# A change to a kernel

A Trainium2 kernel in raw Bass. Each change is traced through the code before it is run; then its result is given, and at the end why.

## The inputs

From the reference program:

~~~python
D_MODEL = 2048
BATCH = 1
SEQ = 256
DEPTH = 1
CHUNK = 64
EPS = 1e-6
GLA_HEADS = 4
GLA_WIDTH = D_MODEL // 2
GLA_DV = GLA_WIDTH // GLA_HEADS
GLA_DK = GLA_DV // 2
GLA_QK = GLA_HEADS * GLA_DK
GLA_GATE_RANK = 16
GLA_TAU = 16.0
MLSTM_HEADS = 4
MLSTM_WIDTH = D_MODEL - GLA_WIDTH
MLSTM_DV = MLSTM_WIDTH // MLSTM_HEADS
MLSTM_DK = MLSTM_DV // 2
MLSTM_QK = MLSTM_HEADS * MLSTM_DK
CONV_WIDTH = 4
IN_SPLITS = (GLA_QK, GLA_QK, GLA_WIDTH, GLA_WIDTH, GLA_GATE_RANK,
             MLSTM_QK, MLSTM_QK, MLSTM_WIDTH, MLSTM_WIDTH, MLSTM_HEADS, MLSTM_HEADS)
IN_COLS = sum(IN_SPLITS)
PEER_HEADS = 8
N_KEYS = 128
N_EXPERTS = N_KEYS * N_KEYS
PEER_QDIM = 256
PEER_TOPK = 16
PEER_BLOCK = 128
PLE_DIM = 256
kernel_name = "hybrid_gla_mlstm_peer_ple"
_drawn_inputs = setup_inputs
def setup_inputs(seed: int = 0) -> dict:
    key = jax.random.key(seed)
    ks = jax.random.split(key, 24)
    f32 = jnp.float32
    def nrm(k, shape, scale):
        return jax.random.normal(k, shape, f32) * scale
    def gain(k, shape):
        return 1.0 + 0.02 * jax.random.normal(k, shape, f32)
    return {
        "x": nrm(ks[0], (BATCH, SEQ, D_MODEL), 1.0),
        "p": nrm(ks[1], (DEPTH, BATCH, SEQ, PLE_DIM), 1.0),
        "norm_mix": gain(ks[2], (DEPTH, D_MODEL)),
        "w_in": nrm(ks[3], (DEPTH, D_MODEL, IN_COLS), D_MODEL ** -0.5),
        "gla_gate_up": nrm(ks[4], (DEPTH, GLA_GATE_RANK, GLA_QK), GLA_GATE_RANK ** -0.5),
        "gla_gate_bias": nrm(ks[5], (DEPTH, GLA_QK), 0.1),
        "gla_norm": gain(ks[6], (DEPTH, GLA_WIDTH)),
        "mlstm_conv_w": nrm(ks[7], (DEPTH, CONV_WIDTH, 2 * MLSTM_QK), CONV_WIDTH ** -0.5),
        "mlstm_conv_b": nrm(ks[8], (DEPTH, 2 * MLSTM_QK), 0.02),
        "mlstm_igate_bias": nrm(ks[9], (DEPTH, MLSTM_HEADS), 0.1),
        "mlstm_fgate_bias": 3.0 + 3.0 * jax.random.uniform(ks[10], (DEPTH, MLSTM_HEADS), f32),
        "mlstm_norm": gain(ks[11], (DEPTH, MLSTM_WIDTH)),
        "w_out": nrm(ks[12], (DEPTH, GLA_WIDTH + MLSTM_WIDTH, D_MODEL), (GLA_WIDTH + MLSTM_WIDTH) ** -0.5),
        "norm_ffn": gain(ks[13], (DEPTH, D_MODEL)),
        "peer_query": nrm(ks[14], (DEPTH, D_MODEL, PEER_HEADS * PEER_QDIM), D_MODEL ** -0.5),
        "peer_sub_keys": nrm(ks[15], (DEPTH, PEER_HEADS, 2, N_KEYS, PEER_QDIM // 2), (PEER_QDIM // 2) ** -0.5),
        "peer_u": nrm(ks[16], (DEPTH, N_EXPERTS, D_MODEL), D_MODEL ** -0.5),
        "peer_v": nrm(ks[17], (DEPTH, N_EXPERTS, D_MODEL), 0.5),
        "norm_ple": gain(ks[18], (DEPTH, D_MODEL)),
        "w_ple": nrm(ks[19], (DEPTH, PLE_DIM, D_MODEL), PLE_DIM ** -0.5),
        "w_ple_gate": nrm(ks[20], (DEPTH, D_MODEL, D_MODEL), D_MODEL ** -0.5),
        "norm_final": gain(ks[21], (D_MODEL,)),
    }
def setup_inputs(seed=0):
    import zlib
    import numpy as np
    out = dict(_drawn_inputs(seed))
    spreads = {}
    factors = {'gla_norm': 24.06,
     'mlstm_conv_b': 3.103,
     'mlstm_igate_bias': 64.0,
     'mlstm_norm': 26.463,
     'norm_ple': 200.0,
     'norm_final': 21.194,
     'norm_ffn': 9.271}
    for name, (base, spread) in spreads.items():
        noise = np.random.default_rng([zlib.crc32(name.encode()), seed]).standard_normal(out[name].shape)
        drawn = base * np.exp(spread * noise) if base else spread * noise
        out[name] = __import__('jax').numpy.asarray(drawn.astype(out[name].dtype))
    for name, factor in factors.items():
        out[name] = (out[name] * factor).astype(out[name].dtype)
    return out
~~~

## The kernel

This version passes the check below. Parts that the changes do not touch are left out, as marked.

~~~python
from contextlib import ExitStack
import concourse.bass as bass
from concourse import mybir
F32 = mybir.dt.float32
F32R = mybir.dt.float32r
BF16 = mybir.dt.bfloat16
I32 = mybir.dt.int32
U32 = mybir.dt.uint32
U8 = mybir.dt.uint8
ALU = mybir.AluOpType
ACT = mybir.ActivationFunctionType
AXX = mybir.AxisListType.X
P = 128
def build(nc, x, p, norm_mix, w_in, gate_up, gate_bias, gla_norm, conv_w, conv_b, ig_bias, fg_bias,
          mlstm_norm, w_out, norm_ffn, peer_query, sub_keys, peer_u, peer_v, norm_ple, w_ple,
          w_ple_gate, norm_final, out):
    _, S, D = x.shape
    NB = S // P
    KT = D // P
    CW = 512
    NQ = 4
    KQ = KT // NQ
# ... lines 23 to 30 left out
    CONV = conv_w.shape[1]
    PH, NK = sub_keys.shape[1], sub_keys.shape[3]
    TOPK = 16
    G = NB * PH
    PLE = p.shape[3]
    LEVELS = P.bit_length() - 1
    DEEP = 4
# ... lines 38 to 43 left out
    NA = (GLR + GATES - C2) // CW
    ND = D // CW
    gB, gG = NA, NA + ND
# ... lines 47 to 50 left out
    with ctx:
        KB = 1024
        def at(name, shape, dt, off):
            return nc.alloc_sbuf_tensor_at(name, shape, dt, offset=off)
        base, top = 16512, 229344
        used = [base]
        def next_to(name, shape, dt):
# ... lines 58 to 61 left out
            t = at(name, shape, dt, used[0])
            used[0] += (size + 31) // 32 * 32
            return t
# ... lines 65 to 80 stand in the diff
        NPAR = 4 * KT + 4 + CONV * 8 + 8
        par = next_to("par", [P, NPAR], F32)
        mask = next_to("mask", [P, LEVELS + 1, P], U8)
        cbias = next_to("cbias", [P, P], F32)
        zero16 = next_to("zero16", [P, CW], BF16)
        diag = next_to("diag", [P, DEEP, P], F32)
        stat = next_to("stat", [P, 64], F32)
        nwt = next_to("nwt", [P, 8], F32)
        scope = used[0]
        pM, pG, pP, pF, pB, pC, pCB = 0, KT, 2 * KT, 3 * KT, 4 * KT, 4 * KT + 4, 4 * KT + 4 + 8 * CONV
# ... lines 91 to 98 left out
        tfp = next_to("tfp", [P, 2, KT // 2, P], F32)
# ... lines 100 to 123 left out
        off_tq = used[0]
        t_q = next_to("t_q", [P, KT, S], F32)
        wple = at("wple", [P, PLE // P, D], F32, off_tq)
# ... lines 127 to 132 stand in the diff
        hn = u_ring[:, 2:4, :]
        off_qt = used[0]
        qt = next_to("qt", [P, 4, S], F32)
        pin = at("pin", [P, NB, PLE], F32, off_qt)
        pt = at("pt", [P, PLE // P, S], F32, off_qt + 2 * KB)
# ... lines 138 to 153 left out
        idxu = next_to("idxu", [P, 2, TOPK], U32)
        idxv = next_to("idxv", [P, 2, TOPK], U32)
# ... lines 156 to 159 left out
        wgt = next_to("wgt", [P, TOPK], F32)
        tick = next_to("tick", [P, 2 * TOPK + 8], F32)
# ... lines 162 to 166 left out
        acc = [pair("acc0"), pair("acc1")]
        mix = [pair("mix0"), pair("mix1")]
# ... lines 169 to 172 left out
        keys_in, nffn_in, nfin_in, p_in, wple_in = (sem(n) for n in ("keys_in", "nffn_in", "nfin_in", "p_in", "wple_in"))
        raw_in = [sem(f"raw_in{q}") for q in range(NQ)]
        hi_done, lo_done, slice_used = sem("hi_done"), sem("lo_done"), sem("slice_used")
# ... lines 176 to 179 left out
        tf_ready, thi_done, tlo_done = sem("tf_ready"), sem("thi_done"), sem("tlo_done")
        ssq_ready, var_ready, sqrt_ready = sem("ssq_ready"), sem("var_ready"), sem("sqrt_ready")
        src_ready = sem("src_ready")
# ... lines 183 to 195 left out
        score_ready, score_taken = sem("score_ready"), sem("score_taken")
        rs_ready = sem("rs_ready")
        xn2_ready, h_ready, h_chunk = sem("xn2_ready"), sem("h_ready"), sem("h_chunk")
        idx_ready, idx_taken, idx_moved = sem("idx_ready"), sem("idx_taken"), sem("idx_moved")
        u_in = [sem(f"u_in{i}") for i in range(DEEP)]
        v_in = [sem(f"v_in{i}") for i in range(DEEP)]
        v_free_dve = sem("v_free_dve")
        u_free, v_free = sem("u_free"), sem("v_free")
        top_ready, gelu_ready, w_ready, diag_ready = sem("top_ready"), sem("gelu_ready"), sem("w_ready"), sem("diag_ready")
        exp_ready = sem("exp_ready")
        peer_ready, peer_taken = sem("peer_ready"), sem("peer_taken")
        pt_ready, ple_ready, gate_ready, gate_last = sem("pt_ready"), sem("ple_ready"), sem("gate_ready"), sem("gate_last")
# ... lines 208 to 214 left out
        names += ["pt"] + [f"pl{c}" for c in range(ND)] + [f"tG{i}" for i in range(4)]
        M = {n: i for i, n in enumerate(names)}
# ... lines 217 to 222 stand in the diff
        def free_sem(name):
            return mix_free[M[name] % 2]
        def take_mix(pe, name):
            m = M[name]
            if m >= n_before_peer and m < n_before_peer + 2:
                pe.wait_ge(peer_taken, 1)
            elif m >= 2:
                pe.wait_ge(mix_free[m % 2], m // 2)
# ... lines 231 to 233 left out
        def src_blocks(phase):
            return {"A": h, "B": y, "G": h}[phase]
        def part(t, phase, i):
# ... lines 237 to 254 stand in the diff
            return acc[1][:, (hh % 2) * CW:(hh % 2 + 1) * CW]
        def qt_of(hh):
            return qt[:, 2 * (hh % 2):2 * (hh % 2) + 2, :]
        with nc.Block() as block:
            @block.sync
            def _(sp):
                for b in range(NB):
                    sp.dma_start(h[:, b, :], x[0, b * P:(b + 1) * P, :]).then_inc(x_in[b], 16)
                sp.wait_ge(par_in, 16 * 8)
                sp.wait_ge(wsm_in, 32)
                def stream(w, g0, n, col0):
                    quarter = slices(w)
                    def chunk(g, col):
                        for q in range(NQ):
                            if not (isinstance(g, int) and g == 0):
                                sp.wait_ge(lo_done, g * NQ + q - NQ + 1)
# ... lines 271 to 283 left out
                def query_slice_used(c, q):
                    if q == NQ - 1:
                        sp.wait_ge(q_ready, 2 * c + 2)
                    else:
                        sp.wait_ge(q_used, c * (NQ - 1) + q + 1)
                quarter = slices(peer_query[0])
                for c in range(ND):
                    for q in range(NQ):
                        if c == 0:
                            sp.wait_ge(lo_done, (gG - 1) * NQ + q + 1)
                        else:
                            query_slice_used(c - 1, q)
                        sp.dma_start(raw[:, q, :, :], quarter[q][:, :, c * CW:(c + 1) * CW]).then_inc(raw_in[q], 16)
# ... lines 297 to 303 stand in the diff
                sp.dma_start(nrow[:, :], norm_final.partition_broadcast(P)).then_inc(nfin_in, 16)
                stream(w_ple_gate[0], gG + 1, ND - 1, CW)
                for b in range(NB):
                    sp.wait_ge(out_ready[b], 1)
                    sp.dma_start(out[0, b * P:(b + 1) * P, :], hn[:, b, :]).then_inc(out_done, 16)
                sp.wait_ge(out_done, 16 * NB)
            @block.gpsimd
            def _(pool):
                nc.gpsimd.memset(ident[:, :], 0.0)
                pool.drain()
                nc.gpsimd.affine_select(out=ident[:, :], in_=ident[:, :], compare_op=ALU.not_equal, fill=1.0,
                                        base=0, pattern=[[-1, P]], channel_multiplier=1)
# ... lines 316 to 323 left out
                nc.gpsimd.affine_select(out=cbias[:, :], in_=cbias[:, :], compare_op=ALU.is_ge, fill=BIG,
                                        base=0, pattern=[[1, P]], channel_multiplier=-1)
                nc.gpsimd.affine_select(out=sel[:, :, :], in_=sel[:, :, :], compare_op=ALU.not_equal, fill=1.0,
                                        base=0, pattern=[[-1, H], [0, P]], channel_multiplier=1)
                pool.drain().then_inc(const_ready, 1)
                pool.wait_ge(tlo_done, 8)
# ... lines 330 to 333 left out
                nc.gpsimd.tensor_copy(i16[:, :], ti[:, 0, :]).then_inc(const_ready, 1)
                u_rows, v_rows = peer_u[0], peer_v[0]
# ... lines 336 to 342 stand in the diff
                        nc.gpsimd.tensor_copy(idxv[:, e, :], idxu[:, 1 - e, :]).then_inc(idx_moved, 1)
                    if up:
                        pool.wait_ge(idx_ready, g + 1)
                        tock(1)
                        nc.gpsimd.tensor_copy(idxu[:, e, :], idxn[:, :]).then_inc(idx_taken, 1)
                        pool.wait_ge(idx_taken, g + 1)
                        tock(2)
# ... lines 350 to 357 stand in the diff
                            pool.wait_ge(u_free, g * TOPK + k + 1)
                            nc.gpsimd.tensor_tensor(tick[:, 2 * k:2 * k + 1], tick[:, 2 * TOPK + 4:2 * TOPK + 5], tick[:, 2 * TOPK + 5:2 * TOPK + 6], ALU.add)
                            nc.gpsimd.indirect_dma_start(
                                u_ring[:, k % DEEP, :], None, u_rows,
# ... lines 362 to 373 stand in the diff
                                bass.IndirectOffsetOnAxis(idxv[:, e, k:k + 1], 0)).then_inc(v_in[k % DEEP], 16)
                nc.gpsimd.memset(tick[:, :], 0.0)
# ... lines 376 to 388 stand in the diff
                    act.activation(junk, src, ACT.Square, accum_out=stat[:, 2 * phase_no + b:2 * phase_no + b + 1]).then_inc(ssq_ready, 1)
                def rms_sqrt(n, lo, hi):
                    act.wait_ge(var_ready, n)
                    act.activation(stat[:, 16 + lo:16 + hi], stat[:, 8 + lo:8 + hi], ACT.Sqrt).then_inc(sqrt_ready, 1)
                def t_hi_part(phase, items=range(4)):
                    no = PH_NO[phase]
                    for i in items:
                        act.wait_ge(tf_ready, 4 * no + i + 1)
                        act.activation(part(tokens_of(phase)[0], phase, i), staged(phase, i), ACT.Copy).then_inc(thi_done, 1)
# ... lines 398 to 413 stand in the diff
                rows(pG, gla_norm.rearrange("a (k p) -> (a k) p", p=P), KT // 2)
                rows(pG + KT // 2, mlstm_norm.rearrange("a (k p) -> (a k) p", p=P), KT // 2)
                rows(pP, norm_ple.rearrange("a (k p) -> (a k) p", p=P), KT)
# ... lines 417 to 479 left out
                def act_slot(s):
# ... lines 481 to 485 left out
                    if s in (18, 19):
                        act.drain()
                        act.wait_ge(const_ready, 1)
                        for c in range((s - 18) * H, (s - 17) * H):
                            ins = act.activation(conv[:, c, :], cin[:, c, 0:S], ACT.Identity, bias=par[:, pCB + c:pCB + c + 1],
                                                 scale=par[:, pC + c:pC + c + 1])
# ... lines 492 to 534 left out
                def softmax_top(g):
                    act.wait_ge(top_ready, g + 1)
                    act.activation(ex[:, :], topc[:, :], ACT.Exp, bias=esm[:, 0:1], accum_out=esm[:, 1:2]).then_inc(exp_ready, 1)
                def gelu_of(g):
                    act.wait_ge(u_free, DEEP + TOPK * (g + 1))
                    act.activation(act_a[:, :], dots[:, :], ACT.Gelu_apprx_tanh).then_inc(gelu_ready, 1)
                def diags(g, picks=range(TOPK)):
                    if picks[0] == 0:
                        act.wait_ge(w_ready, g + 1)
                    for k in picks:
                        act.wait_ge(v_free, g * TOPK + k + 1)
                        act.activation(diag[:, k % DEEP, :], ident[:, :], ACT.Copy, scale=wgt[:, k:k + 1]).then_inc(diag_ready, 1)
                def take_ple(c):
                    wait_mix(act, f"pl{c}")
                    act.activation(ple_tile(c), mix_of(f"pl{c}")[:, :].rearrange("p (b n) -> p b n", b=NB), ACT.Copy).then_inc(free_sem(f"pl{c}"), 1)
# ... lines 550 to 553 left out
                gelu_of(0)
                for g in range(1, 1 + PH - EARLY):
                    softmax_top(g)
# ... lines 557 to 585 stand in the diff
                        act.wait_ge(h_ready, 2 * NB + c - 1)
                    act.wait_ge(slice_used, NQ * (gG + c + 1))
                    for b in range(NB):
                        ins = act.activation(gt[:, c % 2, b, :], acc_view(gG + c)[:, b, :], ACT.Sigmoid, scale=stat[:, 20 + b:21 + b])
                    ins.then_inc(acc_free[(gG + c) % 2], 1)
# ... lines 591 to 600 stand in the diff
                            rms_sqrt(4, 4, 6)
                        if q == 1 and g == gG + 1:
# ... lines 603 to 608 left out
                act.wait_ge(slice_used, NQ * (gG + ND))
                for b in range(NB):
                    act.activation(gt[:, (ND - 1) % 2, b, :], acc_view(gG + ND - 1)[:, b, :], ACT.Sigmoid,
                                   scale=stat[:, 20 + b:21 + b]).then_inc(gate_last, 1)
# ... lines 613 to 619 left out
            def _(dve):
# ... lines 621 to 638 left out
                def t_scale(phase, gain, i):
                    name = f"t{phase}{i}"
                    dve.drain()
                    wait_mix(dve, name)
                    dst = staged(phase, i)
                    n, w = dst.shape[1], dst.shape[2]
                    first = gain + (4 * i if phase == "Q" else 8 * item(phase, i)[1])
                    w_done = tq_ready if phase == "Q" else tf_ready
                    V.tensor_tensor(dst, mix_of(name)[:, :].rearrange("p (k t) -> p k t", t=w),
                                    par[:, first:first + n].unsqueeze(2).to_broadcast([P, n, w]), ALU.mult).then_inc(free_sem(name), 1)
                    dve.drain().then_inc(w_done, 1)
                def t_lo_part(phase, i):
                    dve.wait_ge(thi_done, 4 * PH_NO[phase] + i + 1)
                    hi, lo = tokens_of(phase)
                    V.tensor_tensor(part(lo, phase, i), staged(phase, i), part(hi, phase, i).bitcast(F32),
                                    ALU.subtract).then_inc(tlo_done, 1)
# ... lines 655 to 664 stand in the diff
                dve.drain().then_inc(v_free, DEEP)
                wait_mix(dve, "par")
                V.tensor_copy(par[:, :], mix_of("par")[:, 0:NPAR]).then_inc(free_sem("par"), 1)
                dve.drain()
                for b in range(NB):
                    rms_scale(b + 1, b + 1, b, b + 1)
                    V.tensor_scalar(diag[:, b, :], ident[:, :], stat[:, 16 + b:17 + b], None, ALU.mult).then_inc(src_ready, 1)
# ... lines 672 to 976 left out
                def current_top(g):
                    V.tensor_copy(topc[:, :], cv[:, :])
                    V.tensor_scalar(esm[:, 0:1], cv[:, 0:1], -1.0, None, ALU.mult)
                    dve.drain().then_inc(top_ready, 1)
                def products(g, b, picks=range(TOPK), select=None):
                    for k in picks:
                        dve.wait_ge(u_in[k % DEEP], 16 * (TOPK // DEEP) * g + 16 * (k // DEEP + 1))
                        V.tensor_tensor_reduce(out=u_ring[:, k % DEEP, :], in0=u_ring[:, k % DEEP, :], in1=xn2[:, b, :],
                                               scale=1.0, scalar=0.0, op0=ALU.mult, op1=ALU.add,
                                               accum_out=dots[:, k:k + 1]).then_inc(u_free, 1)
                        if select is not None and k < STAGES:
                            top_k_stage(select, k)
                def weights(g):
                    dve.wait_ge(exp_ready, g + 1)
                    V.reciprocal(esm[:, 2:3], esm[:, 1:2])
                    dve.drain()
                    dve.wait_ge(gelu_ready, g + 1)
                    V.scalar_tensor_tensor(wgt[:, :], ex[:, :], esm[:, 2:3], act_a[:, :], ALU.mult, ALU.mult).then_inc(w_ready, 1)
# ... lines 995 to 1019 left out
                def add_half(b, pairs, i):
# ... lines 1021 to 1023 left out
                    dve.drain().then_inc(src_ready, 1)
                def one_group(g, b, more=()):
# ... lines 1026 to 1029 left out
                        take_scores(hh)
                    weights(g)
                one_group(1, 0, (4, 5))
# ... lines 1033 to 1077 stand in the diff
                    cols = slice(c * CW, (c + 1) * CW)
                    if c == 0:
                        dve.wait_ge(nfin_in, 16)
                    dve.drain()
                    V.tensor_tensor(hn[:, :, cols], h[:, :, cols], nrow[:, cols].unsqueeze(1).to_broadcast([P, NB, CW]), ALU.mult)
                def add_ple(c):
# ... lines 1084 to 1087 left out
                    dve.drain()
                    hv = h[:, :, c * CW:(c + 1) * CW]
# ... lines 1090 to 1096 stand in the diff
                            dve.drain().then_inc(rs_ready, 1)
                        if q == 2 and g > gG:
                            add_ple(g - gG - 1)
                            gain_of(g - gG - 1)
                cols = slice((ND - 1) * CW, D)
                for b in range(NB):
# ... lines 1103 to 1106 left out
                    V.tensor_tensor(h[:, b, cols], h[:, b, cols], gb, ALU.add).then_inc(h_ready, 1)
# ... lines 1108 to 1115 left out
            def _(pe):
                T = nc.tensor
                def transposes(phase, items=range(4)):
                    src = src_blocks(phase)
                    for i in items:
# ... lines 1121 to 1127 stand in the diff
                            if phase == "A":
                                ins = T.matmul(o, src[:, b, kt * P:(kt + 1) * P], diag[:, b, :], start=True, stop=True)
                            else:
                                ins = T.transpose(o, src[:, b, kt * P:(kt + 1) * P], ident[:, :])
                        ins.then_inc(mix_ready, 1)
# ... lines 1133 to 1152 stand in the diff
                        for c in range(CW // P):
                            for n, (w, a) in enumerate(((w_hi, t_hi), (w_hi, t_lo), (w_lo, t_hi))):
                                ins = T.matmul(acc[set_no][:, c * S:(c + 1) * S], w[:, s_slot, k, c * P:(c + 1) * P], a[:, kt, :],
                                               start=(kt == 0 and n == 0 and c % 2 == 0), stop=(kt == KT - 1 and n == 2),
                                               skip_group_check=True)
                    ins.then_inc(slice_used, 1)
# ... lines 1159 to 1165 stand in the diff
                pe.wait_ge(par_in, 16 * 8)
                T.transpose(mix_of("par")[:, 0:NPAR], stack[:, :], ident[0:NPAR, 0:NPAR]).then_inc(mix_ready, 1)
                transposes("A")
                pe.wait_ge(tlo_done, 2)
# ... lines 1170 to 1342 left out
                for b, pairs in enumerate((mix, acc)):
                    if b == 1:
                        pe.wait_ge(score_taken, PH)
                    if b == 0:
                        for i in range(2):
                            last = max(m for m in range(n_before_peer) if m % 2 == i)
                            pe.wait_ge(mix_free[i], last // 2 + 1)
# ... lines 1350 to 1358 stand in the diff
                                               v_ring[:, k % DEEP, j * CW:(j + 1) * CW], start=False, stop=False, skip_group_check=True)
                            ins.then_inc(v_free, 1)
                            if between is not None:
                                between(k)
                    def query_between(g):
                        def between(k):
                            if g < PH - EARLY:
                                query(EARLY + g, (k,))
                            if g > 0 and k == 1:
                                scores(EARLY + g - 1)
                        return between
# ... lines 1370 to 1376 stand in the diff
                        pe.wait_ge(p_in, 16)
                        for bb in range(NB):
                            for k in range(PLE // P):
# ... lines 1380 to 1386 stand in the diff
                                pe.wait_ge(wple_in, 16)
                            for bb in range(NB):
                                for k in range(PLE // P):
# ... lines 1390 to 1420 stand in the diff
def kernel(**inputs):
    import numpy as _np
# ... lines 1423 to 1436 left out
~~~

## The check

Each version is built for the chip and then run in the instruction-level simulator with its race detector on. The run must end, and the outputs must be finite and agree with the reference within bounds. A version can fail by a data race, a semaphore race, a deadlock, NaN or inf, wrong values, a read of memory that it has not written, or a refusal by the build. The simulator fills memory that was never written with NaN and refuses most reads of bytes that still belong to an earlier tile.

## Change 1, to the kernel above

~~~diff
--- before.py
+++ after.py
@@ -65,16 +65,14 @@
         h = next_to("h", [P, NB, D], F32)
         t_hi = next_to("t_hi", [P, KT, S], F32R)
         t_lo = next_to("t_lo", [P, KT, S], F32R)
-        w_hi_gate = at("w_hi_gate", [P, 2, KQ, CW], F32R, base + 16 * KB)
-        w_lo_gate = at("w_lo_gate", [P, 2, KQ, CW], F32R, base + 32 * KB)
+        t_hi_gate = at("t_hi_gate", [P, KT, S], F32R, base + 16 * KB)
+        t_lo_gate = at("t_lo_gate", [P, KT, S], F32R, base + 32 * KB)
         sc = at("sc", [P, G, 2 * NK], F32, base + 16 * KB)
         raw = next_to("raw", [P, NQ, KQ, CW], F32)
         off_w = used[0]
         w_hi = next_to("w_hi", [P, 2, KQ, CW], F32R)
         w_lo = next_to("w_lo", [P, 2, KQ, CW], F32R)
         v_ring = at("v_ring", [P, DEEP, D], F32, off_w)
-        t_hi_gate = at("t_hi_gate", [P, KT, S], F32R, off_w)
-        t_lo_gate = at("t_lo_gate", [P, KT, S], F32R, off_w + 16 * KB)
         conv = at("conv", [P, 2 * H, S], F32, used[0])
         nrow = next_to("nrow", [P, D], F32)
         ident = next_to("ident", [P, P], F32)
@@ -127,6 +125,10 @@
         off_u = used[0]
         u_ring = next_to("u_ring", [P, DEEP, D], F32)
         keys = at("keys", [P, 2 * PH, P], F32, off_u)
+        gate_at = [off_tq, off_w, off_w + 16 * KB]
+        wg_hi = [at(f"wg_hi{i}", [P, KQ, CW], F32R, o) for i, o in enumerate(gate_at)]
+        wg_lo = [at(f"wg_lo{i}", [P, KQ, CW], F32R, o + 8 * KB) for i, o in enumerate(gate_at)]
+        tfp_gate = at("tfp_gate", [P, 2, KT // 2, P], F32, scope + 8 * KB)
         gt = at("gt", [P, 2, NB, CW], F32, off_u)
         ple01 = at("ple01", [P, 2, NB, CW], F32, scope)
         junk_g = [xn2[:, 1, :], u_ring[:, 1, :]]
@@ -217,6 +219,8 @@
         def ple_tile(c):
             return (ple01 if c < 2 else ple23)[:, c % 2, :, :]
         def mix_of(name):
+            if name in ("tG2", "tG3"):
+                return acc[int(name[-1]) - 2]
             return mix[M[name] % 2]
         def wait_mix(eng, name):
             eng.wait_ge(mix_ready, M[name] + 1)
@@ -237,18 +241,22 @@
             b, kh = item(phase, i)
             return t[:, kh * 8:kh * 8 + 8, b * P:(b + 1) * P]
         def staged(phase, i):
-            return t_q[:, 4 * i:4 * i + 4, :] if phase == "Q" else tfp[:, i % 2, :, :]
-        dve_picks = range(DEEP - 1, TOPK, DEEP)
-        pe_picks = [k for k in range(TOPK) if k not in dve_picks]
-        def free_before(k):
-            return DEEP + (G - 1) * TOPK + pe_picks.index(k - DEEP) + 1
+            return t_q[:, 4 * i:4 * i + 4, :] if phase == "Q" else (tfp_gate if phase == "G" else tfp)[:, i % 2, :, :]
+        dve_picks = range(1, TOPK, 2)
+        pe_picks = range(0, TOPK, 2)
+        last_rows = [(False, 0), (False, 1), (True, 0), (False, 2), (True, 1), (False, 3), (True, 2), (False, 4),
+                     (True, 3), (False, 5), (True, 4), (False, 6), (True, 5), (True, 6), (True, 7), (False, 7)]
         L0 = 11
         PH_NO = {"A": 0, "B": 1, "G": 2}
         EARLY = 6
         def tokens_of(phase):
             return (t_hi_gate, t_lo_gate) if phase == "G" else (t_hi, t_lo)
-        def weights_of(s):
-            return (w_hi_gate, w_lo_gate) if s >= NQ * gG else (w_hi, w_lo)
+        def high_of(s):
+            return wg_hi[s % 3][:, :, :] if s >= NQ * gG else w_hi[:, s % 2, :, :]
+        def low_of(s):
+            return wg_lo[s % 3][:, :, :] if s >= NQ * gG else w_lo[:, s % 2, :, :]
+        def acc_of(g):
+            return (mix + acc)[g - gG] if g >= gG else acc[g % 2]
         def q_bank(hh):
             return acc[0][:, (hh % 2) * CW:(hh % 2 + 1) * CW]
         def score_bank(hh):
@@ -297,7 +305,7 @@
                 quarter = slices(w_ple_gate[0])
                 for q in range(NQ):
                     if q == NQ // 2:
-                        sp.wait_ge(v_in[DEEP - 1], 16 * (TOPK // DEEP) * G)
+                        sp.wait_ge(v_in[DEEP - 1], 16 * ((TOPK // DEEP) * (G - 1) + len(pe_picks) // DEEP))
                     query_slice_used(ND - 1, q)
                     sp.dma_start(raw[:, q, :, :], quarter[q][:, :, 0:CW]).then_inc(raw_in[q], 16)
                 sp.wait_ge(xn2_ready, NB)
@@ -336,7 +344,7 @@
                 def tock(i):
                     c = 2 * TOPK + i
                     nc.gpsimd.tensor_tensor(tick[:, c:c + 1], tick[:, c + 4:c + 5], tick[:, c + 4:c + 5], ALU.add)
-                def step(g, e, up, down, lead=0, last=False):
+                def step(g, e, up, down, lead=0):
                     if down:
                         pool.wait_ge(idx_taken, g)
                         tock(0)
@@ -350,8 +358,6 @@
                     if down:
                         pool.wait_ge(idx_moved, g)
                         tock(3)
-                    if lead:
-                        pool.dma_start(wple[:, :, :], w_ple[0].rearrange("(k p) n -> p k n", p=P)).then_inc(wple_in, 16)
                     for i in range(TOPK + lead):
                         if up and i < TOPK:
                             k = i
@@ -362,12 +368,7 @@
                                 bass.IndirectOffsetOnAxis(idxu[:, e, k:k + 1], 0)).then_inc(u_in[k % DEEP], 16)
                         if down and i >= lead:
                             k = i - lead
-                            if not last or k < DEEP:
-                                pool.wait_ge(v_free, (g - 1) * TOPK + k + 1)
-                            elif k in dve_picks:
-                                pool.wait_ge(v_free_dve, k // DEEP)
-                            else:
-                                pool.wait_ge(v_free, free_before(k))
+                            pool.wait_ge(v_free, (g - 1) * TOPK + k + 1)
                             nc.gpsimd.tensor_tensor(tick[:, 2 * k + 1:2 * k + 2], tick[:, 2 * TOPK + 4:2 * TOPK + 5], tick[:, 2 * TOPK + 5:2 * TOPK + 6], ALU.add)
                             nc.gpsimd.indirect_dma_start(
                                 v_ring[:, k % DEEP, :], None, v_rows,
@@ -376,13 +377,35 @@
                 pool.drain()
                 step(0, 0, True, False)
                 step(1, 1, True, True)
-                with pool.Fori(2, G - 2, 2) as g:
+                with pool.Fori(2, PH, 2) as g:
                     step(g, 0, True, True)
                     step(g + 1, 1, True, True)
+                pool.wait_ge(score_ready, PH)
                 pool.dma_start(pin[:, :, :], p[0, 0].rearrange("(b q) n -> q b n", q=P)).then_inc(p_in, 16)
+                pool.dma_start(wple[:, :, :], w_ple[0].rearrange("(k p) n -> p k n", p=P)).then_inc(wple_in, 16)
+                with pool.Fori(PH, G - 2, 2) as g:
+                    step(g, 0, True, True)
+                    step(g + 1, 1, True, True)
                 step(G - 2, 0, True, True)
                 step(G - 1, 1, True, True, lead=2)
-                step(G, 0, False, True, last=True)
+                pool.wait_ge(idx_taken, G)
+                tock(0)
+                nc.gpsimd.tensor_copy(idxv[:, 0, :], idxu[:, 1, :]).then_inc(idx_moved, 1)
+                pool.wait_ge(idx_moved, G)
+                tock(3)
+                for for_pe, j in last_rows:
+                    k = (pe_picks if for_pe else dve_picks)[j]
+                    if for_pe:
+                        pool.wait_ge(v_free, (G - 1) * TOPK + j + 1)
+                    elif j < DEEP:
+                        pool.wait_ge(u_free, G * TOPK + j + 1)
+                    else:
+                        pool.wait_ge(v_free_dve, j - DEEP + 1)
+                    nc.gpsimd.tensor_tensor(tick[:, k:k + 1], tick[:, 2 * TOPK + 4:2 * TOPK + 5], tick[:, 2 * TOPK + 5:2 * TOPK + 6], ALU.add)
+                    ring, landed = (v_ring, v_in) if for_pe else (u_ring, u_in)
+                    nc.gpsimd.indirect_dma_start(
+                        ring[:, j % DEEP, :], None, v_rows,
+                        bass.IndirectOffsetOnAxis(idxv[:, 0, k:k + 1], 0)).then_inc(landed[j % DEEP], 16)
             @block.scalar
             def _(act):
                 def rms_square(src, junk, phase_no, b):
@@ -398,16 +421,18 @@
                 def split_hi(s):
                     g, q = s // NQ, s % NQ
                     act.wait_ge(raw_in[q], 16 * (g + 1 + (ND if g >= gG else 0)))
-                    if s >= 2:
+                    if s >= NQ * gG + 3:
+                        act.wait_ge(slice_used, s - 2)
+                    elif 2 <= s < NQ * gG:
                         act.wait_ge(slice_used, s - 1)
-                    act.activation(weights_of(s)[0][:, s % 2, :, :], raw[:, q, :, :], ACT.Copy).then_inc(hi_done, 1)
+                    act.activation(high_of(s), raw[:, q, :, :], ACT.Copy).then_inc(hi_done, 1)
                 def copy_out(g, dst, func, scale=1.0):
                     act.wait_ge(slice_used, NQ * (g + 1))
                     act.activation(dst, acc_view(g), func, scale=scale).then_inc(acc_free[g % 2], 1)
                 def acc_view(g):
                     if g < 4:
                         return acc[g % 2][:, :].rearrange("p (s t) -> p s t", t=S)
-                    return acc[g % 2][:, :].rearrange("p (b n) -> p b n", n=CW)
+                    return acc_of(g)[:, :].rearrange("p (b n) -> p b n", n=CW)
                 def rows(dst0, vec, n):
                     act.dma_start(stack[dst0:dst0 + n, :], vec).then_inc(par_in, 16)
                 rows(pM, norm_mix.rearrange("a (k p) -> (a k) p", p=P), KT)
@@ -557,29 +582,35 @@
                     diags(g - 1)
                     take_query(EARLY + g - 1)
                     gelu_of(g)
-                with act.Fori(1 + PH - EARLY, G - 1) as g:
+                with act.Fori(1 + PH - EARLY, G - 2) as g:
                     softmax_top(g)
                     diags(g - 1)
                     gelu_of(g)
-                softmax_top(G - 1)
-                diags(G - 2, range(0, 4))
+                softmax_top(G - 2)
+                diags(G - 3, range(0, 4))
                 for c in range(ND - 1):
-                    diags(G - 2, range(4 * c + 4, 4 * c + 8))
+                    diags(G - 3, range(4 * c + 4, 4 * c + 8))
                     if c < ND - 2:
                         take_ple(c)
-                gelu_of(G - 1)
+                gelu_of(G - 2)
                 take_ple(ND - 2)
                 take_ple(ND - 1)
                 act.drain().then_inc(ple_ready, ND)
+                softmax_top(G - 1)
+                diags(G - 2)
+                gelu_of(G - 1)
                 act.wait_ge(w_ready, G)
-                for k in pe_picks:
-                    act.wait_ge(v_free, (G - 1) * TOPK + k + 1 if k < DEEP else free_before(k))
-                    act.activation(diag[:, k % DEEP, :], ident[:, :], ACT.Copy, scale=wgt[:, k:k + 1]).then_inc(diag_ready, 1)
-                split_hi(NQ * gG)
+                for j, k in enumerate(pe_picks):
+                    if j == 4:
+                        t_hi_part("G", (0, 1))
+                    if j == 5:
+                        split_hi(NQ * gG)
+                    act.wait_ge(v_free, (G - 1) * TOPK + j + 1)
+                    act.activation(diag[:, j % DEEP, :], ident[:, :], ACT.Copy, scale=wgt[:, k:k + 1]).then_inc(diag_ready, 1)
+                act.wait_ge(v_free, DEEP + (G - 1) * TOPK + 6)
                 split_hi(NQ * gG + 1)
                 act.wait_ge(peer_ready, NB)
-                act.wait_ge(v_free_dve, len(dve_picks))
-                t_hi_part("G", (0, 1))
+                split_hi(NQ * gG + 2)
                 t_hi_part("G", (2, 3))
                 def gate(c):
                     if c >= 2:
@@ -591,10 +622,11 @@
                     act.drain().then_inc(gate_ready, 1)
                 for g in range(gG, gG + ND):
                     for q in range(NQ):
-                        if g * NQ + q >= NQ * gG + 2:
+                        if g * NQ + q >= NQ * gG + 3:
                             split_hi(g * NQ + q)
                         if (g, q) == (gG, 2):
                             act.wait_ge(h_ready, 2 * NB)
+                            act.wait_ge(tlo_done, 12)
                             for b in range(NB):
                                 rms_square(h[:, b, :], junk_g[b], 2, b)
                         if (g, q) == (gG, 3):
@@ -655,10 +687,11 @@
                 def split_lo(s):
                     q = s % NQ
                     dve.wait_ge(hi_done, s + 1)
-                    if s >= 2:
+                    if s >= NQ * gG + 3:
+                        dve.wait_ge(slice_used, s - 2)
+                    elif 2 <= s < NQ * gG:
                         dve.wait_ge(slice_used, s - 1)
-                    hi, lo = weights_of(s)
-                    V.tensor_tensor(lo[:, s % 2, :, :], raw[:, q, :, :], hi[:, s % 2, :, :].bitcast(F32),
+                    V.tensor_tensor(low_of(s), raw[:, q, :, :], high_of(s).bitcast(F32),
                                     ALU.subtract).then_inc(lo_done, 1)
                 dve.wait_ge(const_ready, 1)
                 dve.drain().then_inc(u_free, DEEP)
@@ -1033,45 +1066,55 @@
                 for hh in range(EARLY, PH):
                     one_group(hh - EARLY + 2, 0, (hh,))
                 for b in range(NB):
-                    with dve.Fori(max(b * PH, PH - EARLY + 2), (b + 1) * PH - 2 * (b == NB - 1)) as g:
+                    with dve.Fori(max(b * PH, PH - EARLY + 2), (b + 1) * PH - 3 * (b == NB - 1)) as g:
                         one_group(g, b)
                 dve.drain()
-                current_top(G - 2)
+                current_top(G - 3)
                 add_half(0, mix, 0)
                 add_half(0, mix, 1)
                 dve.drain().then_inc(h_ready, 1)
                 dve.drain().then_inc(peer_taken, 1)
+                products(G - 3, NB - 1, select=G - 2)
+                weights(G - 3)
+                dve.drain()
+                current_top(G - 2)
+                wait_mix(dve, "pt")
+                V.tensor_copy(pt[:, :, :], mix_of("pt")[:, 0:2 * S].rearrange("p (k t) -> p k t", t=S)).then_inc(free_sem("pt"), 1)
+                dve.drain().then_inc(pt_ready, 1)
                 products(G - 2, NB - 1, select=G - 1)
                 weights(G - 2)
                 dve.drain()
                 current_top(G - 1)
-                wait_mix(dve, "pt")
-                V.tensor_copy(pt[:, :, :], mix_of("pt")[:, 0:2 * S].rearrange("p (k t) -> p k t", t=S)).then_inc(free_sem("pt"), 1)
-                dve.drain().then_inc(pt_ready, 1)
                 products(G - 1, NB - 1)
                 weights(G - 1)
-                def add_row(k):
-                    dve.wait_ge(v_in[k % DEEP], 16 * (TOPK // DEEP) * (G - 1) + 16 * (k // DEEP + 1))
-                    V.scalar_tensor_tensor(h[:, 1, :], v_ring[:, k % DEEP, :], wgt[:, k:k + 1], h[:, 1, :],
+                def add_row(j):
+                    k = dve_picks[j]
+                    dve.wait_ge(u_in[j % DEEP], 16 * ((TOPK // DEEP) * G + j // DEEP + 1))
+                    V.scalar_tensor_tensor(h[:, 1, :], u_ring[:, j % DEEP, :], wgt[:, k:k + 1], h[:, 1, :],
                                            ALU.mult, ALU.add).then_inc(v_free_dve, 1)
                     dve.drain()
                 dve.drain()
-                for k in dve_picks:
-                    if k == dve_picks[-2]:
-                        t_scale("G", pP, 0)
-                        t_scale("G", pP, 1)
-                    if k == dve_picks[-1]:
-                        split_lo(NQ * gG)
-                        split_lo(NQ * gG + 1)
-                    add_row(k)
+                add_row(0)
+                add_row(1)
+                t_scale("G", pP, 0)
+                t_scale("G", pP, 1)
+                add_row(2)
+                add_row(3)
+                t_lo_part("G", 0)
+                t_lo_part("G", 1)
+                add_row(4)
+                split_lo(NQ * gG)
+                add_row(5)
+                add_row(6)
+                add_row(7)
                 add_half(1, acc, 0)
-                t_lo_part("G", 0)
                 add_half(1, acc, 1)
                 dve.drain().then_inc(h_ready, 1)
                 dve.drain().then_inc(peer_taken, 1)
-                t_lo_part("G", 1)
+                split_lo(NQ * gG + 1)
                 t_scale("G", pP, 2)
                 t_scale("G", pP, 3)
+                split_lo(NQ * gG + 2)
                 t_lo_part("G", 2)
                 t_lo_part("G", 3)
                 def gain_of(c):
@@ -1090,7 +1133,7 @@
                     V.tensor_tensor(hv, hv, gv_, ALU.add).then_inc(h_ready, 1)
                 for g in range(gG, gG + ND):
                     for q in range(NQ):
-                        if g * NQ + q >= NQ * gG + 2:
+                        if g * NQ + q >= NQ * gG + 3:
                             split_lo(g * NQ + q)
                         if (g, q) == (gG, 3):
                             rms_scale(4, 6, 4, 6)
@@ -1121,7 +1164,8 @@
                         name = f"t{phase}{i}"
                         b, kh = item(phase, i)
                         pe.wait_ge(src_ready, {"A": b, "B": NB + kh, "G": 2 * NB + 2 * b + kh}[phase] + 1)
-                        take_mix(pe, name)
+                        if name not in ("tG2", "tG3"):
+                            take_mix(pe, name)
                         for k in range(8):
                             kt = kh * 8 + k
                             o = mix_of(name)[:, k * P:(k + 1) * P]
@@ -1133,20 +1177,22 @@
                 def begin_chunk(set_no, uses):
                     if uses is not None:
                         pe.wait_ge(acc_free[set_no], uses)
-                def token_slice(set_no, s_slot, q, lo_count, blocks=range(NB)):
-                    t_hi, t_lo = tokens_of("G" if lo_count > NQ * gG else "B")
-                    w_hi, w_lo = weights_of(lo_count - 1)
+                def token_slice(q, lo_count, blocks=range(NB)):
+                    hi, lo = tokens_of("G" if lo_count > NQ * gG else "B")
+                    w_high, w_low = high_of(lo_count - 1), low_of(lo_count - 1)
+                    into = acc_of((lo_count - 1) // NQ)
                     pe.wait_ge(lo_done, lo_count)
                     for k in range(KQ):
                         kt = q * KQ + k
                         for b in blocks:
                             tok = slice(b * P, (b + 1) * P)
-                            for n, (a, w) in enumerate(((t_hi, w_hi), (t_hi, w_lo), (t_lo, w_hi))):
-                                ins = T.matmul(acc[set_no][:, b * CW:(b + 1) * CW], a[:, kt, tok], w[:, s_slot, k, :],
+                            for n, (a, w) in enumerate(((hi, w_high), (hi, w_low), (lo, w_high))):
+                                ins = T.matmul(into[:, b * CW:(b + 1) * CW], a[:, kt, tok], w[:, k, :],
                                                start=(kt == 0 and n == 0), stop=(kt == KT - 1 and n == 2))
                     if blocks[-1] == NB - 1:
                         ins.then_inc(slice_used, 1)
-                def column_slice(set_no, s_slot, q, lo_count):
+                def column_slice(q, lo_count):
+                    set_no, s_slot = (lo_count - 1) // NQ % 2, q % 2
                     pe.wait_ge(lo_done, lo_count)
                     for k in range(KQ):
                         kt = q * KQ + k
@@ -1159,7 +1205,7 @@
                 def chunk(g, kind, after=None):
                     begin_chunk(g % 2, g // 2 if g >= 2 else None)
                     for q in range(NQ):
-                        kind(g % 2, (g * NQ + q) % 2, q, g * NQ + q + 1)
+                        kind(q, g * NQ + q + 1)
                         if after is not None:
                             after(g * NQ + q)
                 pe.wait_ge(const_ready, 1)
@@ -1350,9 +1396,9 @@
                     for i in range(2):
                         for j in range(2):
                             T.matmul(pairs[i][:, j * CW:(j + 1) * CW], zero16[:, 0:P], zero16[:, :], start=True, stop=False, skip_group_check=True)
-                    def down(g, picks, last=False, between=None):
+                    def down(g, picks, between=None):
                         for k in picks:
-                            pe.wait_ge(diag_ready, g * TOPK + (pe_picks.index(k) if last else k) + 1)
+                            pe.wait_ge(diag_ready, g * TOPK + k + 1)
                             pe.wait_ge(v_in[k % DEEP], 16 * (TOPK // DEEP) * g + 16 * (k // DEEP + 1))
                             for j in range(4):
                                 ins = T.matmul(pairs[j // 2][:, (j % 2) * CW:(j % 2 + 1) * CW], diag[:, k % DEEP, :],
@@ -1370,7 +1416,7 @@
                     if b == 0:
                         for g in range(PH - EARLY + 1):
                             down(g, range(TOPK), between=query_between(g))
-                    with pe.Fori(b * PH + (PH - EARLY + 1) * (b == 0), (b + 1) * PH - 2 * (b == NB - 1)) as g:
+                    with pe.Fori(b * PH + (PH - EARLY + 1) * (b == 0), (b + 1) * PH - 3 * (b == NB - 1)) as g:
                         down(g, range(TOPK))
                     if b == NB - 1:
                         take_mix(pe, "pt")
@@ -1380,7 +1426,7 @@
                                 ins = T.transpose(mix_of("pt")[:, k * S + bb * P:k * S + (bb + 1) * P], pin[:, bb, k * P:(k + 1) * P], ident[:, :])
                         ins.then_inc(mix_ready, 1)
                         for c in range(ND):
-                            down(G - 2, range(4 * c, 4 * c + 4))
+                            down(G - 3, range(4 * c, 4 * c + 4))
                             take_mix(pe, f"pl{c}")
                             if c == 0:
                                 pe.wait_ge(pt_ready, 1)
@@ -1390,31 +1436,28 @@
                                     ins = T.matmul(mix_of(f"pl{c}")[:, bb * CW:(bb + 1) * CW], pt[:, k, bb * P:(bb + 1) * P],
                                                    wple[:, k, c * CW:(c + 1) * CW], start=(k == 0), stop=(k == PLE // P - 1))
                             ins.then_inc(mix_ready, 1)
-                        down(G - 1, pe_picks[:6], last=True)
+                        down(G - 2, range(TOPK))
                         transposes("G", (0, 1))
-                        down(G - 1, pe_picks[6:], last=True)
+                        down(G - 1, range(0, 6))
+                        pe.wait_ge(tlo_done, 10)
+                        token_slice(0, NQ * gG + 1, blocks=(0,))
+                        down(G - 1, range(6, 8))
                     for i in range(2):
                         for j in range(2):
                             ins = T.matmul(pairs[i][:, j * CW:(j + 1) * CW], zero16[:, 0:P], zero16[:, :], start=False, stop=True, skip_group_check=True)
                     ins.then_inc(peer_ready, 1)
-                for q in range(2):
-                    pe.wait_ge(tlo_done, 9)
-                    pe.wait_ge(src_ready, 2 * NB + 3)
-                    token_slice(gG % 2, q, q, gG * NQ + q + 1, blocks=(0,))
-                    transposes("G", (2 + q,))
-                pe.wait_ge(tlo_done, 11)
-                for q in range(2):
-                    token_slice(gG % 2, q, q, gG * NQ + q + 1, blocks=(1,))
+                token_slice(1, NQ * gG + 2, blocks=(0,))
+                transposes("G", (2,))
+                token_slice(2, NQ * gG + 3, blocks=(0,))
+                transposes("G", (3,))
                 pe.wait_ge(tlo_done, 12)
-                for q in range(2, NQ):
-                    token_slice(gG % 2, q % 2, q, gG * NQ + q + 1)
-                pe.wait_ge(peer_taken, 2)
+                for q in range(3):
+                    token_slice(q, NQ * gG + q + 1, blocks=(1,))
+                token_slice(3, NQ * gG + 4)
                 for c in range(1, ND):
                     g = gG + c
-                    if c >= 2:
-                        begin_chunk(g % 2, g // 2)
                     for q in range(NQ):
-                        token_slice(g % 2, q % 2, q, g * NQ + q + 1)
+                        token_slice(q, g * NQ + q + 1)
 _INS = ['x', 'p', 'norm_mix', 'w_in', 'gla_gate_up', 'gla_gate_bias', 'gla_norm', 'mlstm_conv_w', 'mlstm_conv_b',
         'mlstm_igate_bias', 'mlstm_fgate_bias', 'mlstm_norm', 'w_out', 'norm_ffn', 'peer_query', 'peer_sub_keys',
         'peer_u', 'peer_v', 'norm_ple', 'w_ple', 'w_ple_gate', 'norm_final']
~~~

### Trace

1. Hunks in order.
- Buffers: `t_hi_gate`, `t_lo_gate` move to base+16K and base+32K. New `wg_hi[i]`, `wg_lo[i]` (8 KiB each) sit at `gate_at = [off_tq, off_w, off_w + 16 * KB]`; `tfp_gate` is at scope+8K.
- `mix_of`: tG2 and tG3 go to `acc[0]` and `acc[1]`.
- Helpers: `dve_picks` are the odd rows, `pe_picks` the even rows; `last_rows`, `high_of`/`low_of` (slot `s % 3`) and `acc_of` are new.
- sync: a new `v_in[3]` count.
- gpsimd: `pin` and `wple` load after group PH; the last group's rows go to `v_ring` (PE) or `u_ring` (DVE).
- scalar: `split_hi` waits, ple moved to group G-3, last-group diags interleaved with splits.
- vector: `split_lo` waits, `add_row` from `u_ring`, reordered t_scale/t_lo/split.
- tensor: `token_slice` signature, group order, gate chunks on mix then acc, `begin_chunk` waits removed.

2. Constants: NB=2, KT=16, CW=512, NQ=KQ=ND=DEEP=4, PH=8, G=16, TOPK=16. The definitions behind `NA = (GLR + GATES - C2) // CW` are left out. The input projection has 6168 columns, 24 of them in the two small pieces (rank 16, gates 4+4). The remaining 6144 make 12 chunks of 512. With GLR=3072, C2=3088 and GATES=6160 taken as the column offsets, the formula gives (3072+6160-3088)//512 = 12. So NA=12, gG=16, NQ*gG=64.

3. PSUM: may tG2 enter `acc[0]`? The transpose waits src_ready for block 1, half 0, which `add_half(1, acc, 0)` posts after a drain that follows its read of `acc[0]`. tG3 is the same with half 1. Chunks gG+2 and gG+3 write acc only after lo_done 73 and 77, and those `split_lo` calls come on Vector after `t_scale("G", pP, 2)` and 3 with their drains. This closes the removed `begin_chunk` waits.

4. Chunk gG goes to `mix[0]`. `token_slice(0, 65, blocks=(0,))` runs between downs into acc. It waits lo_done 65; `split_lo(64)` follows t_scale 0 and 1, which read tG0 and tG1 from mix and drain. The two column halves of `mix[0]` are separate 2 KiB banks, so the start flag of block 1 later does not clear block 0's bits; the Trainium skill's PSUM page limits a clear to one bank. Closed.

5. u_ring in the last group: `pool.wait_ge(u_free, G * TOPK + j + 1)` for j=0 is 257 = 4 initial + 253 products, so row k=12 of the last group (slot 0) is done. For j=3 it is 260, k=15. `add_row` waits u_in at 16*(64 + j//4 + 1), and its second use of each slot is gated by `v_free_dve`. Closed.

6. v_ring in the last group: PE row j waits `v_free >= 240 + j + 1`. `v_free` starts at 4. For j=0, 241 means 237 rows consumed, so row 12 of group 14 (slot 0) is free. For j=4, 245 means 241 consumed: row j=0 of the last group. Row j=4 then goes into `v_ring` row 0, j=5 into row 1, j=6 into row 2, j=7 into row 3. `v_in[3]` ends at 16*(60+2), which matches sync's new wait.

7. Gate slots: `high_of(s)` is `wg_hi[s % 3]` and 64 % 3 = 1. So s=64 uses `gate_at[1] = off_w`: `wg_hi[1]` covers 8 KiB there, exactly `v_ring[:, 0, :]` (2048 fp32), and `wg_lo[1]` is `v_ring[:, 1, :]`. s=65 takes slot 2, v_ring rows 2 and 3. s=66 takes slot 0, the t_q/wple area.

8. Is row 0 finished when `split_hi(64)` writes it? Scalar's loop at j=4 runs `t_hi_part("G", (0, 1))`, waits v_free 245 and issues diag 4. At j=5 `split_hi(NQ * gG)` comes before that iteration's wait. Inside it, `if s >= NQ * gG + 3` is false and `elif 2 <= s < NQ * gG` is false, so only raw_in is awaited. The strongest v_free seen is 245: row j=0 consumed. Row j=4 is loaded into the same bytes by a gpsimd DMA gated by the same 245, and read by PE after `v_in[0]` and diag 4. Consumption of j=4 raises v_free to 249, which Scalar has not awaited.

9. Could another path order them? `t_hi_part("G", (0, 1))` waits tf_ready from t_scale 0 and 1 on Vector. Those follow `add_row(0)` and `add_row(1)` and the tG transposes, which PE issues before `down(G - 1, range(0, 6))`. They say nothing about row j=4. raw_in[0] for this chunk waits on the query's use of raw, far earlier. No edge from the j=4 DMA or matmul reaches the Scalar write.

10. Companion places. `split_lo(64)` on Vector writes `v_ring` row 1 after `add_row(4)` and hi_done; row j=5 is loaded there after v_free 246 and read by `down(G - 1, range(0, 6))`. The Vector waits cover u_in and hi_done, not that read. `split_hi(65)` follows `v_free >= 250`, rows j=0..5 done, but writes v_ring row 2, where j=6 is still pending; PE reads j=6 only after slice 64.

11. The waits suit another mapping: s=64 in the t_q area (free after ple), s=65 in rows 0-1 after six rows, s=66 in rows 2-3 after peer_ready. That mapping needs NQ*gG divisible by 3, and 64 is not. The hidden definition of NA leaves a small doubt, since gG=15 or 12 would close steps 8 to 10; twelve full chunks of w_in speak against it.

12. Deadlock check: PE after six downs waits lo_done 65 and tlo_done 10. Vector reaches `split_lo(64)` after `add_row(4)`, whose gpsimd row needs only `v_free_dve` 1 and earlier v_free values up to 244. Scalar's `split_hi(64)` does not need the later downs. No cycle appears.

13. Ranking: the unordered Scalar write of `wg_hi[1]` over `v_ring` row 0 against the j=4 row DMA and its matmul comes first and is present on every schedule; rows 1 and 2 follow. Wrong values would be a consequence, but the race detector meets the conflict first. The forecast is a data race, with the reservation on NA.

Verdict before the run: it fails with a data race (chance of passing: 21 in 100).

### Result

The version failed with a data race.

~~~text
RaceCondition: Single-core race (core 0)
WRITE(v_ring_58) without proper synchronization with prior op WRITE(wg_hi1_104) which is Activation instruction #449, but this WRITE is only synchronized with Activation instructions through #442. The current op is SDMA packets on SWDGE queue 0 (qPoolDynamic) engines 0,1,2,3,4,5,6,7,8,9,10,11,12,13,14,15 (#510 on engine 0).
Prior Instruction I-2776 : ACT Activation wait:S[raw_in0]>=336 out=[dt.float32r@wg_hi1_104_set:[[2048, 128], [1, 2048]]] in=[dt.float32@raw_55_set:[[8192, 128], [1, 2048]], 0, 1, 0] func=ActivationFunctionType.Copy  update:S[hi_done]++1
Current Instruction I-2110 :  PL DMACopy out=[dt.float32@v_ring_58_set:[[8192, 128], [1, 2048]]] in=[dt.float32@in_peer_v_dram_set:[[2048, 16384], [1, 2048]], dt.uint32@idxv_132_set+8:[[32, 128], [1, 1]], R[Pool_last_index_2108]] queue=qPoolDynamic mode=Copy oob_is_err=True cce_op=AluOpType.bypass single_packet=False ant_dge_precooked=False  update:S[v_in0]+=16
Prior Instruction Traceback:
  File 
~~~

## Trying a fix

Steps 8 and 11 found it: `raw_in0>=336` is 16*21, so gG=16, and slice 64's `wg_hi1` meets the DMA into `v_ring` row 0. Indexing from `NQ * gG` restores the waits' mapping. Also, step 12 missed a cycle: `token_slice(2)` and `t_scale("G", pP, 3)` await each other.

~~~diff
--- before.py
+++ after.py
@@ -253,7 +253,7 @@
             return (t_hi_gate, t_lo_gate) if phase == "G" else (t_hi, t_lo)
         def high_of(s):
-            return wg_hi[s % 3][:, :, :] if s >= NQ * gG else w_hi[:, s % 2, :, :]
+            return wg_hi[(s - NQ * gG) % 3][:, :, :] if s >= NQ * gG else w_hi[:, s % 2, :, :]
         def low_of(s):
-            return wg_lo[s % 3][:, :, :] if s >= NQ * gG else w_lo[:, s % 2, :, :]
+            return wg_lo[(s - NQ * gG) % 3][:, :, :] if s >= NQ * gG else w_lo[:, s % 2, :, :]
         def acc_of(g):
             return (mix + acc)[g - gG] if g >= gG else acc[g % 2]
@@ -1114,6 +1114,6 @@
                 split_lo(NQ * gG + 1)
                 t_scale("G", pP, 2)
+                split_lo(NQ * gG + 2)
                 t_scale("G", pP, 3)
-                split_lo(NQ * gG + 2)
                 t_lo_part("G", 2)
                 t_lo_part("G", 3)
~~~

Slice 64 now fills the `wple` bytes after `take_ple(ND - 1)`, slice 65 rows 0 and 1 after `v_free` 250, and slice 66 rows 2 and 3 after `peer_ready`. With `split_lo(66)` ahead of `t_scale` 3, lo_done 67 no longer needs tG3, which PE transposes after that slice. Left-out aliases around `tfp_gate`, or another fault later in the run, remain the risk; a pass is likelier than not. Chance of passing: 77 in 100.

The patched version passed the check.

The pass confirms that the three edits together suffice; the patched version was not run on a chip. The two index edits cure the race and keep the three-slot rotation. The swap answers a cycle read from the code, which no run showed, and no edit was run alone. It puts scaling tG3 after `split_lo(NQ * gG + 2)`, behind slice 66's high part.

## Why change 1 failed

Two engines' accesses to the same bytes, at least one of them a write, need a chain of waits between them; the message names two writes. Before the change, `w_hi_gate` lay in the old `t_hi` bytes, outside `v_ring`.

A second rule decides the cycle: a wait hangs when its increment follows, on another engine, something that needs an instruction after the wait. Earlier, PE transposed tG3 before the slices from q = 2 on.

A chip would be harmed (not run): an expert row could replace the weights before `token_slice(0, ...)` reads them, or the weights could replace the row before its matmul.

The trace in hindsight. The forecast of a data race was right. Steps 7 and 8 decided it. Step 1 has a slip that does not bear on the verdict: gpsimd issues the `pin` and `wple` loads after `step` for group PH - 1 and before group PH. The result settles the reservation of steps 2 and 11, which rested on a left-out line.

Step 12 is false twice. "v_free values up to 244": before DVE row 4, `last_rows` holds only PE rows 0 to 2, so the highest is 243; "needs only" also leaves out the `u_free` waits of DVE rows 0 to 3, up to 260.

"No cycle appears": PE's `token_slice(2, NQ * gG + 3, blocks=(0,))` waits for `lo_done` 67, supplied by `split_lo(NQ * gG + 2)`. Vector issues that after `t_scale("G", pP, 3)`, which needs tG3, transposed only after that slice. The failing run stopped at the race and did not reach this deadlock.

To carry over. When rotating buffers alias memory that becomes free in a set order, compute the slot of the first real index, not of zero, and match each slot to its wait. Where any engine's order is rewritten, follow each wait to its increment through the last item.
